# A change to a kernel

A Trainium2 kernel in Tile. Each change is traced through the code before it is run; then its result is given, and at the end why.

## The inputs

From the reference program:

~~~python
D_MODEL = 1024
BATCH = 1
SEQ = 512
DEPTH = 1
DEC_BATCH = 1
DEC_SEQ = 1024
PAST_LEN = 128
CONV_WIDTH = D_MODEL
CONV_KERNEL = 31
CONV_PAD = CONV_KERNEL // 2
SGU_WIDTH = D_MODEL
SGU_GROUPS = 8
SGU_GROUP_DIM = SGU_WIDTH // SGU_GROUPS
CHUNK = 128
RMS_EPS = 1e-6
LN_EPS = 1e-5
IN_COLS_LIST = [CONV_WIDTH, CONV_WIDTH, CONV_WIDTH, SGU_WIDTH, SGU_WIDTH, SGU_WIDTH, D_MODEL, D_MODEL]
IN_COLS = int(sum(IN_COLS_LIST))
IN_SPLITS = [int(v) for v in np.cumsum(IN_COLS_LIST)[:-1]]
kernel_name = "hybrid_conv_sgu_gated_encoder"
_first_inputs = setup_inputs
_narrow_inputs = setup_inputs
~~~

The reference program's inputs, by name, type and shape:

~~~text
x_prompt: float32 [1, 512, 1024]
x_sample: float32 [1, 1024, 1024]
c_prompt: float32 [1, 1024]
c_sample: float32 [1, 1024]
w_ada: float32 [1, 1024, 3072]
b_ada: float32 [1, 3072]
g_pre: float32 [1, 1024]
w_in: float32 [1, 1024, 8192]
conv_w: float32 [1, 31, 1024]
conv_b: float32 [1, 1024]
conv_ln_g: float32 [1, 1024]
conv_ln_b: float32 [1, 1024]
conv_proj: float32 [1, 1024, 1024]
sgu_ln_g: float32 [1, 1024]
sgu_ln_b: float32 [1, 1024]
sgu_ws: float32 [1, 8, 128, 128]
sgu_bs: float32 [1, 8, 128]
sgu_proj: float32 [1, 1024, 1024]
w_out: float32 [1, 1024, 1024]
g_post: float32 [1, 1024]
~~~

## The kernel

This version passes the check below. Parts that the changes do not touch are left out, as marked.

~~~python
from contextlib import ExitStack
import concourse.bass as bass
import concourse.tile as tile
from concourse import mybir
from concourse._compat import with_exitstack
F32 = mybir.dt.float32
F32R = mybir.dt.float32r
I32 = mybir.dt.int32
AF = mybir.ActivationFunctionType
ALU = mybir.AluOpType
P = 128
D = 1024
NK = 8
T = 512
KW = 31
PAD = 15
RMS_EPS = 1e-6
LN_EPS = 1e-5
WKW = T + 32
# ... lines 20 to 26 left out
LAG = 1.0
PLAIN = 5.25
PROD = PLAIN / 2
LEAD_LOAD = 4 * PLAIN
LEAD_SPLIT = 2.4 * PLAIN
class Step:
    def __init__(self, mm, a1=None, d1=None, a2=None, d2=None, pre=None, dur=PLAIN, need=None, act=0.6):
        self.mm, self.a1, self.d1, self.a2, self.d2, self.pre = mm, a1, d1, a2, d2, pre
# ... lines 35 to 42 stand in the diff
        self.j, self.i, self.k = j, i, 0
class Act:
    def __init__(self, a, b):
        self.t = [a, b]
    def hi(self, k):
        return self.t[k // 4][:, 0, k % 4, :]
    def lo(self, k):
        return self.t[k // 4][:, 1, k % 4, :]
@with_exitstack
def layer_kernel(ctx: ExitStack, tc, x_p, x_s, xt_p, xt_a, xt_b, par, w_blk, w_v, cproj, sproj, w_out, w_ada, w_gate, wsT, bs,
                 b_gate, g_post, y_p, y_s):
    nc = tc.nc
    cst = ctx.enter_context(tc.tile_pool(name="cst", bufs=1))
    s16 = ctx.enter_context(tc.tile_pool(name="s16", bufs=7))
    c8p = ctx.enter_context(tc.tile_pool(name="c8p", bufs=1))
    ring = ctx.enter_context(tc.tile_pool(name="ring", bufs=4))
    tp = ctx.enter_context(tc.tile_pool(name="tp", bufs=1))
# ... lines 60 to 70 stand in the diff
        return s16.tile([P, NK, T], F32, tag="s", name="S")
    def opnd():
        return s16.tile([P, 2, 4, T], F32R, tag="s", name="A")
    def c8():
        return c8p.tile([P, 4160], F32, tag="c8", name="c8")
    def new_act():
        return Act(opnd(), opnd())
# ... lines 78 to 83 left out
    clk = {"pe": 0.0, "dve": 0.0, "act": 0.0}
    def dv(cost, fn):
        fn()
        clk["dve"] += cost
    def dwait(t):
        clk["dve"] = max(clk["dve"], t)
    def ac(cost, fn):
        fn()
        clk["act"] = max(clk["act"], clk["dve"] + 0.1) + cost
        return clk["act"] + 0.15
    def until(t):
        while clk["dve"] < t:
            yield "wait"
    def load(dst, src):
        SP.dma_start(dst, src)
        return clk["dve"] + 5.0
# ... lines 100 to 133 left out
    GP.affine_select(out=ident, in_=ones, pattern=[[1, P]], compare_op=ALU.is_equal, fill=0.0,
                     base=0, channel_multiplier=-1)
# ... lines 136 to 141 left out
    steps = []
    starts = []
    ev = {}
    def at(t, kind, fn):
        ev.setdefault((t, kind), []).append(fn)
    def raw_tile():
        return ring.tile([P, D], F32, tag="raw", name="raw")
    def part_tile(n):
        return ring.tile([P, D], F32R, tag=n, name=n)
    live = {"raw": 0}
# ... lines 152 to 158 left out
    def unit_load(u):
        if u.raw is None:
            u.raw = raw_get(u.src)
    def load_some(s):
        while loadq and loadq[0][0] <= s and live["raw"] < 4:
            unit_load(loadq.pop(0)[1])
# ... lines 165 to 172 stand in the diff
            u.hi = part_tile("hi")
# ... lines 174 to 189 stand in the diff
    pe_items = []
    def poll(now):
        for it in list(pe_items):
# ... lines 193 to 196 left out
    def fill(t_end, n=1000):
        while clk["dve"] < t_end and n > 0 and bg:
            i = 0
            while i < len(bg):
# ... lines 201 to 203 left out
                elif r == "wait":
# ... lines 205 to 210 left out
    def force(gen, done):
        while not done():
            r = next(gen, None)
            if r is None:
                if gen in bg:
                    bg.remove(gen)
                assert done(), "the job ended early"
                return
            if r == "wait":
                clk["dve"] += 0.3
                poll(clk["dve"])
    class Tile:
        pass
    def pe_later(lag, cost, fn):
        box = {}
        def go(now):
            box["b"] = fn()
            box["t"] = now
        pe_items.append((clk["dve"] + lag, cost, go))
        return box
    def ready(box):
        while "b" not in box or clk["dve"] < box["t"] + 0.3:
            yield "wait"
    def parts(src):
        hi, lo = wk(dt=F32R), wk(dt=F32R)
        yield from until(ac(0.53, lambda: S.copy(hi, src)))
        dv(0.62, lambda: V.tensor_sub(lo, src, hi.bitcast(F32)))
        yield "op"
        return hi, lo
# ... lines 240 to 246 stand in the diff
        box = pe_later(LAG, 0.43, go)
        yield from ready(box)
        return box["b"]
    def sum_squares(get):
        q, sq, done = [], {}, {}
        def add(j):
            dwait(done[j])
            dv(0.62, lambda: V.tensor_add(q[j % 2], q[j % 2], sq.pop(j)))
# ... lines 255 to 269 left out
    def rstd_bcast(q, eps):
        b = yield from bcast_mean(q)
        v, y, tt, uu = wk(), wk(), wk(), wk()
        dv(0.62, lambda: V.tensor_scalar(v, b, eps, None, op0=ALU.add))
        yield "op"
        for c, f in rsqrt_ops(y, v, tt, uu, 0.73, 0.47):
            dv(c, f)
            yield "op"
        return y
# ... lines 279 to 285 stand in the diff
            while free and nxt < NK and nxt in t.hglu:
# ... lines 287 to 295 stand in the diff
                continue
            ch = active[0]
            if len(active) > 1 and ch is last:
                ch = active[1]
            win = hgs[ch.i][:, ch.k:ch.k + w]
            wt = prm[:, PC["conv_w"] + ch.j * KW + ch.k:PC["conv_w"] + ch.j * KW + ch.k + 1]
            acc = ch.acc
            if ch.k == 0:
                b = pc("conv_b", ch.j)
                dv(0.1 + 0.5 * w / 1000, lambda: V.tensor_scalar(acc, win, wt, b, op0=ALU.mult, op1=ALU.add))
            else:
                dv(0.13 + w / 960 + (0 if ch is not last else 0.12),
                   lambda: V.scalar_tensor_tensor(acc, in0=win, scalar=wt, in1=acc, op0=ALU.mult, op1=ALU.add))
            last = ch
            ch.k += 1
            if ch.k == KW:
                active.remove(ch)
                free.append(ch.i)
                out(ch.j, acc)
            yield "op"
    def ln_gen(t, acc):
# ... lines 317 to 328 left out
        s_ = yield from tree(lambda j: acc[j])
# ... lines 330 to 357 left out
    def mm_rows(banks, u, act, kc, rows=range(4)):
# ... lines 359 to 371 left out
    def mm_prod(dst, wh, wl, a, first, last):
        wh3 = wh.rearrange("p (k c) -> p k c", k=4)
        wl3 = wl.rearrange("p (k c) -> p k c", k=4)
        for k in range(4):
            hi, lo = a[:, 0, k, :], a[:, 1, k, :]
            st, sp = first and k == 0, last and k == 3
            PE.matmul(dst, lhsT=wh3[:, k, :], rhs=hi, start=st, stop=False, skip_group_check=True)
            PE.matmul(dst, lhsT=wh3[:, k, :], rhs=lo, start=False, stop=False, skip_group_check=True)
            PE.matmul(dst, lhsT=wl3[:, k, :], rhs=hi, start=False, stop=sp, skip_group_check=True)
    def add_step(st, *units):
# ... lines 382 to 389 stand in the diff
            box[0] = b
        st = add_step(Step(mm, a1, d1, a2, d2, pre, need=need), u)
        def quarter(b, wh, wl, q):
            box[0] = b
            mm_quarter(b, wh, wl, act(), q)
        st.quarter = quarter
        return st
    def split_act(act, k, src):
        hi, lo = act.hi(k), act.lo(k)
        def a():
            S.copy(hi, src["f"])
# ... lines 401 to 403 left out
    def put(dst, src):
        SP.dma_start(dst, src)
    def steps_v(t, need=None):
        for h in range(2):
# ... lines 408 to 416 stand in the diff
                        t.v = t.v_home()
                        t.bn = smp.tile([P, 4, 12], F32, tag="bn", name="bn", bufs=1)
                    for i in range(4):
                        S.activation(t.v[:, i, h * T:(h + 1) * T], banks[i], AF.Gelu_apprx_tanh)
                def d1(h=h):
                    for i in range(4):
                        dv(0.65, lambda: V.bn_stats(out=t.bn[:, i, h * 6:h * 6 + 6], in_=t.v[:, i, h * T:(h + 1) * T]))
                def d2(h=h):
# ... lines 425 to 432 left out
                    for i in range(4):
                        dv(0.65, lambda: V.tensor_scalar(t.v[:, i, :], t.v[:, i, :], mv[:, i, 0:1], r[:, i:i + 1],
                                                         op0=ALU.subtract, op1=ALU.mult))
                    if t.after_v:
                        t.after_v()
                last = kc == 3
# ... lines 439 to 445 stand in the diff
        return m
    def mix_out(mx, m, g):
        V.scalar_tensor_tensor(
            mx.rearrange("p (i q) -> p i q", i=4), in0=m.rearrange("p (i q) -> p i q", i=4),
            scalar=pc("sln_g", g), in1=bias_t[:, g:g + 1, :].to_broadcast([P, 4, P]),
            op0=ALU.mult, op1=ALU.add)
    def mul_m(t, co, b, s_, mB, src):
        f = wk()
        dv(0.66, lambda: V.tensor_mul(f, b, s_))
        dv(0.7, lambda: V.tensor_add(f, f, mB))
        src["f"] = f
    def steps_o(t, final, on_end=None):
        for h in range(2):
            banks = []
            for kc in range(4):
# ... lines 461 to 467 stand in the diff
                            for i in range(4):
                                for c in (1, 2, 3):
                                    mm_rows(banks, t.wl[c - 1], t.m, c, (i,))
                        return
                    mm_rows(banks, u, t.m, kc)
                def a1(h=h, kc=kc, banks=banks):
                    if kc == 3:
# ... lines 475 to 478 left out
                        for i in range(4):
                            S.activation(junk, banks[i], AF.Square, scale=1.0 / 32, accum_out=t.q[:, h, i:i + 1])
                def d1(h=h, kc=kc, banks=banks):
                    if kc == 3:
                        if h == 1 and final:
                            out_last(t, banks)
                            return
                        c = slice(h * T, h * T + T)
                        for i in range(4):
# ... lines 488 to 494 stand in the diff
                        t.o_begun = True
                    st.extra = start
# ... lines 497 to 500 left out
    def out_rstd(t, i0, n):
# ... lines 502 to 527 left out
    def prompt_steps(t):
        for j in range(NK):
            bv, bg_, st = {}, {}, {}
            def a1(st=st, bg_=bg_):
                st["s"] = wk()
                S.activation(st["s"], bg_[0], AF.Sigmoid)
            def d1(j=j, st=st, bv=bv):
                h = st["s"]
                dv(0.62, lambda: V.tensor_mul(h, bv[0], h))
# ... lines 537 to 544 stand in the diff
            def a1(g=g, b=b):
                if g == 0:
                    t.u = slot()
                S.activation(t.u[:, g, :], b[0], AF.Gelu_apprx_tanh)
            col_step(t, w_blk[24 + g], lambda: t.h, a1=a1, box=b)
        for g in range(NK):
            b, st, src = {}, {}, {}
            def pre(g=g, st=st):
                st["m"] = mix_mm(t, g)
                return 1.1
            def a1(b=b, st=st):
                st["z"] = wk()
                S.activation(st["z"], b[0], AF.Silu)
            def d1(g=g, st=st, src=src):
                if g == 0:
                    t.hB = new_act()
                mx = wk()
# ... lines 562 to 566 left out
            def a2(g=g, src=src):
                split_act(t.hB, g, src)[0]()
            def d2(g=g, src=src):
# ... lines 570 to 572 left out
        def gB(co):
            b = {}
            def a1():
# ... lines 576 to 578 left out
        def pB(co):
            b = {}
            def d1():
                if co == 0:
                    t.mB = slot()
                s_ = sg.pop(co)
# ... lines 585 to 587 left out
        for co in range(1, NK):
# ... lines 589 to 591 left out
        def gA(co):
            b = {}
            def a1():
# ... lines 595 to 598 left out
        def Z(j):
            b, st, src = {}, {}, {}
            def a1():
# ... lines 602 to 608 left out
            def d1():
# ... lines 610 to 613 left out
            def a2():
                split_act(t.hA, j, src)[0]()
            def d2():
                split_act(t.hA, j, src)[1]()
            col_step(t, w_blk[16 + j], lambda: t.h, a1=a1, d1=d1, a2=a2, d2=d2, box=b)
        for co in range(NK):
# ... lines 620 to 623 left out
        for co in range(NK):
            b, src = {}, {}
            def d1(co=co, b=b, src=src):
# ... lines 627 to 629 left out
            def a2(co=co, src=src):
                split_act(t.m, co, src)[0]()
            def d2(co=co, src=src):
                split_act(t.m, co, src)[1]()
            col_step(t, cproj[co], lambda: t.hA, d1=d1, a2=a2, d2=d2, box=b)
        steps_o(t, False)
    def prompt_conv(t):
        c = c8()
        hgs = [c[:, i * WKW:i * WKW + T + 2 * PAD] for i in range(3)]
        for h in hgs:
            dv(0.08, lambda: V.memset(h[:, 0:PAD], 0.0))
# ... lines 641 to 648 stand in the diff
    halves = (sa, sb)
    A = {}
    ud = {}
    s4d = {}
    def norm_gen(t):
        tiles = {}
        def fetch(j):
            if j < NK:
                x = wk()
                tiles[j] = (x, load(x, t.xt[:, j, :]))
# ... lines 659 to 668 left out
    def plain_gen(t, c, keep, place=lambda: True):
        tiles, acts = {}, {}
        def fetch(k):
            if k < 4:
                x = wk()
                tiles[k] = (x, load(x, t.xt[:, 4 * c + k, :]))
        def lo(k):
            kg = 4 * c + k
            x, t1 = acts.pop(k)
            yield from until(t1)
            dv(0.68, lambda: V.scalar_tensor_tensor(
                o[:, 1, k, :], in0=x, scalar=s_t[:, 1, kg:kg + 1], in1=o[:, 0, k, :].bitcast(F32),
                op0=ALU.add, op1=ALU.subtract))
            yield "op"
        while not place():
            yield "wait"
# ... lines 685 to 703 left out
    done = set()
    def norms():
# ... lines 706 to 708 left out
    def prep1():
        while "norms" not in done:
            yield "wait"
# ... lines 712 to 714 left out
    def prep2():
        while (1, 1) not in done:
            yield "wait"
        yield from plain_gen(sb, 0, done)
        while not t0.out_done:
            yield "wait"
        o = {n: opnd() for n in ("S3", "S2", "S1")}
        A.update(o)
        tiles = {}
        def fetch(k):
            if k < 4:
                r = {}
                for h, c in ((0, 0), (1, 0), (1, 1), (0, 1)):
                    x = wk()
                    r[h, c] = (x, load(x, ud[h, 4 * c + k]))
                tiles[k] = r
        fetch(0)
        for k in range(4):
# ... lines 733 to 741 left out
            def lo_(n, src, bias, t1):
                hi, lo = o[n][:, 0, k, :], o[n][:, 1, k, :]
                yield from until(t1)
                if bias is None:
                    dv(0.65, lambda: V.tensor_sub(lo, src, hi.bitcast(F32)))
                else:
                    dv(0.68, lambda: V.scalar_tensor_tensor(lo, in0=src, scalar=bias, in1=hi.bitcast(F32),
                                                            op0=ALU.add, op1=ALU.subtract))
                yield "op"
# ... lines 751 to 763 left out
    def prep3():
        while "S" not in done:
            yield "wait"
# ... lines 767 to 772 left out
        t1 = {}
# ... lines 774 to 784 left out
    def mix_gen(t):
# ... lines 786 to 790 left out
        for g in range(NK):
            ask(g + 1)
            box = boxes.pop(g)
            yield from ready(box)
            mx = wk()
# ... lines 796 to 798 left out
        t.mixed = True
    pairs = []
    def pair(src1, src2, finish):
        u1, u2 = Unit(src1, len(steps)), Unit(src2, len(steps))
        w = {}
        st = {}
        i0 = len(steps)
        def half(tl, i):
            return tl[:, i * T:(i + 1) * T]
        def prod(name, wt, i, opn, first, last, a1=None, d1=None, a2=None, need=None, act=0.6):
            def mm():
                if first:
                    st[name] = bank()
                mm_prod(st[name], half(w[wt][0], i), half(w[wt][1], i), A[opn], first, last)
            s_ = add_step(Step(mm, a1, d1, a2, dur=PROD, need=need, act=act))
            return s_
        def snap(name, of):
            def a1():
# ... lines 817 to 826 left out
            dv(0.68, lambda: V.tensor_add(st["u2"], st["Z"], st["u2"]))
# ... lines 828 to 835 left out
        prod("Y", "a", 1, (0, 1), True, True, d1=d_c11, a2=lambda: finish("C11", st), act=0.0)
        prod("X", "b", 0, "S2", False, False, a1=snap("u2", "X"), d1=times("C11"), need="S")
        prod("Z", "b", 1, "S1", True, False, a1=snap("s5", "Z"))
        prod("X", "c", 0, "S3", False, False, a1=snap("u3", "X"), d1=d_c22, a2=lambda: finish("C22", st))
        prod("Z", "c", 1, "S4", False, True, d1=d_c12, a2=lambda: finish("C12", st), need="S4", act=0.0)
        steps[-1].d2 = times("C22")
        prod("X", "d", 0, (1, 1), False, True, a1=lambda: finish("C21", st),
             d1=times("C12", "C21") or (lambda: finish("end", st)))
# ... lines 844 to 901 stand in the diff
        outs[name, h, j] = d
        put(d, src)
    def pair_func(name, func, j):
        def finish(what, st):
            if what in ("C11", "C22", "C12"):
                h, jj = {"C11": (0, j), "C12": (0, j + 1), "C22": (1, j + 1)}[what]
                x = st[what]
                S.activation(x, x, func)
                clk["act"] = max(clk["act"], clk["dve"]) + 0.6
                spill(name, h, jj, x)
            elif what == "C21":
                x = wk()
                S.activation(x, st["X"], func)
                spill(name, 1, j, x)
        return finish
    def pair_mul(name, func, other, j):
        box = {}
        where = {"C11": (0, j), "C12": (0, j + 1), "C22": (1, j + 1), "C21": (1, j)}
        def ask(what):
            x = wk()
            SP.dma_start(x, outs.pop((other,) + where[what]))
            box[where[what]] = x
        def finish(what, st):
            if what in ("C11", "C22", "C12"):
                x = st[what]
                S.activation(x, x, func)
                clk["act"] = max(clk["act"], clk["dve"]) + 0.6
                box[what] = x
            elif what == "C21":
                x = wk()
                S.activation(x, st["X"], func)
                box[what] = x
        def mul(what):
            x, o = box.pop(what), box.pop(where[what])
            dv(0.66, lambda: V.tensor_mul(x, x, o))
            spill(name, *where[what], x)
        finish.mul, finish.ask = mul, ask
        return finish
    def pair_glu(j):
        def finish(what, st):
# ... lines 942 to 945 left out
            elif what == "end":
                d = scratch(D)
                dv(0.66, lambda: V.tensor_mul(st["C12"], st["C12"], st["C11"]))
                put(d[:, 0:T], st["C12"])
                dv(0.66, lambda: V.tensor_mul(st["C22"], st["X"], st["C22"]))
                put(d[:, T:D], st["C22"])
                sm.hglu[j] = d
        return finish
    sm = Tile()
    sm.hglu = {}
    accd = {}
# ... lines 957 to 975 stand in the diff
        tt = 0
        for j in range(NK):
            tt = load(t.acc[j], accd[j][:, t.half * T:(t.half + 1) * T])
        yield from until(tt + 4.0)
        yield from ln_gen(t, t.acc)
        zs = {}
        def fetch(j):
# ... lines 983 to 1042 stand in the diff
            SP.dma_start(x, outs[name, t.half, co])
            t.gates[name, co] = x
    def post_B(t):
        for co in range(NK):
            b = {}
            def d1(co=co, b=b):
                if co == 0:
# ... lines 1050 to 1056 stand in the diff
            b, src = {}, {}
            def d1(co=co, b=b, src=src):
                if co == 0:
                    t.m = new_act()
                mul_m(t, co, b[0], t.gates.pop(("gA", co)), t.mB[:, co, :], src)
            def a2(co=co, src=src):
# ... lines 1063 to 1069 stand in the diff
    t0.v_home, t0.after_v = (lambda: tok(slot())), None
# ... lines 1071 to 1083 stand in the diff
        return tok(c8()[:, 0:NK * T].rearrange("p (k d) -> p k d", k=NK))
    def v_home_b():
        force(sa.mix, lambda: sa.mixed)
        return v_home()
    sa.v_home, sb.v_home = v_home, v_home_b
    def after(t):
        def go():
            start_bg(t, "mix", mix_then(t), first=True)
        return go
# ... lines 1093 to 1100 stand in the diff
        def both():
            if old:
                old()
            fn()
        steps[s].extra = both
    prompt_steps(t0)
    o_end = len(steps)
    p1, p2, p3 = prep1(), prep2(), prep3()
    also(t0.z_end - 1, lambda: bg.append(p1))
    also(o_end - 1, lambda: bg.append(p2))
    steps_v(sa, need=[(p1, (0, 0)), (p1, (0, 1))])
    steps_v(sb, need=[(p1, (1, 1)), (p2, (1, 0))])
    also(len(steps) - 1, lambda: bg.insert(0, p3))
# ... lines 1114 to 1146 stand in the diff
        if isinstance(need, str):
            if need == "S":
                force(p1, lambda: (1, 1) in done)
            force(gens[need], lambda: need in done)
        elif isinstance(need, list):
# ... lines 1152 to 1164 stand in the diff
        tstart.append(tt)
        tt += st.dur + (1.1 if st.pre else 0.0)
    def when(use, lead):
        s = use
        while s > 0 and tstart[s] > tstart[use] - lead:
            s -= 1
        return s
    NH = 7
    for s, st in enumerate(steps):
        for u in getattr(st, "units", ()):
# ... lines 1175 to 1188 stand in the diff
    def h_hi(t, k):
        S.activation(t.h.hi(k), t.x[k], AF.Identity, bias=s_t[:, t.g, k:k + 1])
    def h_lo(t, k):
        V.scalar_tensor_tensor(t.h.lo(k), in0=t.x[k], scalar=s_t[:, t.g, k:k + 1], in1=t.h.hi(k).bitcast(F32),
                               op0=ALU.add, op1=ALU.subtract)
    x0 = slot()
    for h in range(2):
        SP.dma_start(x0[:, 4 * h:4 * h + 4, :], t0.xt[:, 4 * h:4 * h + 4, :])
    t0.x = [x0[:, k, :] for k in range(NK)]
    raw = {}
# ... lines 1199 to 1206 left out
    def item_load(i):
# ... lines 1208 to 1211 left out
        live["raw"] += 1
        for c in range(4):
            q, j = divmod(4 * i + c, NH)
            SP.dma_start(qraw[i][:, 256 * c:256 * c + 256], steps[j].units[0].src[:, 256 * q:256 * q + 256])
    def item_split(i):
# ... lines 1217 to 1223 stand in the diff
        S.copy(qhi[i], qraw[i])
        V.tensor_sub(qlo[i], qraw[i], qhi[i].bitcast(F32))
        live["raw"] -= 1
# ... lines 1227 to 1229 left out
    for g in range(4):
        ada_load(0, g)
    item_load(1)
# ... lines 1233 to 1239 stand in the diff
    sc4 = smp.tile([P, NK, 4], F32, tag="sc4", name="sc4", bufs=1)
    sc4r = smp.tile([P, NK, 4], F32R, tag="sc4r", name="sc4r", bufs=1)
    V.memset(sc4, 0.0)
    S.activation(sc, cs, AF.Silu)
    S.copy(sc4[:, :, 0:2], sc)
    S.copy(sc4r[:, :, 0:2], sc)
# ... lines 1246 to 1261 left out
    t0.h = new_act()
    ast = new_act()
    mrow = {}
    def mod_split(q, g):
        a = ast.t[g // 2]
        ks = slice(2 * (g % 2), 2 * (g % 2) + 2)
        S.copy(a[:, 0, ks, :], raw[q, g])
# ... lines 1269 to 1275 stand in the diff
                PE.matmul(b, lhsT=sc4[:, k, :], rhs=raw[q, g][:, k - 2 * g, :], start=(k == 0), stop=(k == NK - 1))
            else:
                PE.matmul(b, lhsT=sc4r[:, k, :], rhs=ast.hi(k), start=(k == 0), stop=False)
                PE.matmul(b, lhsT=sc4r[:, k, :], rhs=ast.lo(k), start=False, stop=(k == NK - 1))
        if g == 3:
            r = wk()
            S.copy(r[0:4, :], b)
# ... lines 1283 to 1289 stand in the diff
        mtg = smp.tile([P, 2, 2, 2], F32, tag="mtg", name="mtg")
        S.copy(mts.rearrange("p m k f -> p (m k f)"), mt[:, 0:16])
        ks = slice(2 * q, 2 * q + 2)
        V.tensor_tensor(out=mtg, in0=mts[:, :, :, 0:2], in1=mts[:, :, :, 2:4], op=ALU.add)
        for g in range(2):
            V.tensor_tensor(out=s_t[:, g, ks], in0=mtg[:, 0, :, g], in1=p8("b_sh")[:, ks], op=ALU.add)
            V.tensor_tensor(out=a_t[:, g, ks], in0=mtg[:, 1, :, g], in1=bsc1[:, ks], op=ALU.add)
# ... lines 1297 to 1306 left out
    V.tensor_scalar(v0, b_ss, RMS_EPS, None, op0=ALU.add)
# ... lines 1308 to 1312 left out
    ubank = {}
    for q in range(4):
        for j in range(NH):
# ... lines 1316 to 1321 left out
            if j < 4 and q + 2 < 4:
                ada_load(q + 2, j)
            if j < 2 and q + 1 < 4:
# ... lines 1325 to 1331 stand in the diff
            if j in (1, 2) and q + 1 < 4:
                mod_mm(q + 1, 2 * j - 2)
                mod_mm(q + 1, 2 * j - 1)
# ... lines 1335 to 1343 left out
    V.tensor_tensor(out=s2_t, in0=s_t[:, 1, 0:4], in1=s_t[:, 1, 4:8], op=ALU.add)
    bsb = tp.tile([P, D], F32, tag="T34", name="bsb")
    SP.dma_start(wsT_t, wsT)
    SP.dma_start(bsb, bs.to_broadcast([P, D]))
    def bias_gen():
        for h in range(2):
            def go(h=h):
# ... lines 1351 to 1357 stand in the diff
                dv(0.25, lambda: V.scalar_tensor_tensor(
                    bias_t[:, gi, :], in0=box["b"][:, i * P:(i + 1) * P], scalar=pc("sln_b", gi),
                    in1=bsb[:, gi * P:(gi + 1) * P], op0=ALU.mult, op1=ALU.add))
                yield "op"
    def gate_gen():
        G[0] = tp.tile([P, D], F32, tag="T12", name="G0")
        for c in range(2):
# ... lines 1365 to 1382 left out
            for g in range(2):
# ... lines 1384 to 1388 left out
                if g == 1:
                    gd[c] = scratch(T)
                    put(gd[c], o)
                yield "op"
    def early():
        while not t0.taps:
            yield "wait"
        yield from gate_gen()
        yield from norms()
# ... lines 1398 to 1404 stand in the diff
        evs.setdefault((max(s, NH), kind), []).extend((s, f) for f in fns)
    def events(s, kind):
        for _, f in sorted(evs.pop((s, kind), []), key=lambda e: e[0]):
            f()
    for s in range(NH, n + 1):
        p = steps[s - 1]
        st = steps[s] if s < n else None
# ... lines 1412 to 1424 left out
        if p.d1:
            dwait(pe0 + 0.7)
            p.d1()
        if p.a2:
            p.a2()
            clk["act"] = max(clk["act"], clk["dve"]) + 0.6
# ... lines 1431 to 1437 stand in the diff
            if clk["dve"] > t_need and clk["dve"] > clk["pe"] - st.dur:
                clk["pe"] = clk["dve"] + st.dur
                pe1 = clk["pe"]
            st.mm()
        load_some(s)
        if st is not None and st.extra:
# ... lines 1444 to 1452 left out
def _layout(np, i):
# ... lines 1454 to 1458 left out
    def halves(w):
# ... lines 1460 to 1469 left out
    out = dict(
        x_p=f["x_prompt"][0], x_s=f["x_sample"][0], par=par,
        xt_p=chan(f["x_prompt"][0]), xt_a=chan(f["x_sample"][0][:512]), xt_b=chan(f["x_sample"][0][512:]),
        w_blk=blocks(w_in), w_v=halves(w_in[:, 4096:5120]),
        cproj=blocks(f["conv_proj"][0]), sproj=blocks(f["sgu_proj"][0]), w_out=halves(f["w_out"][0]),
# ... lines 1475 to 1481 left out
def kernel(**inputs):
# ... lines 1483 to 1490 left out
    for name in _INS:
        a = lay[name]
        arrays[f"in_{name}_dram"] = a
        args.append(nc.dram_tensor(f"in_{name}_dram", a.shape, _mybir.dt.from_np(a.dtype), kind="ExternalInput").ap())
    for i, (shape, dtype) in enumerate(_OUTS):
        dt = _mybir.dt.from_np(_np.dtype(dtype))
        args.append(nc.dram_tensor(f"out_{i}_dram", shape, dt, kind="ExternalOutput").ap())
# ... lines 1498 to 1502 left out
~~~

## The check

Each version is built for the chip and then run in the instruction-level simulator with its race detector on. The run must end, and the outputs must be finite and agree with the reference within bounds. A version can fail by a data race, a semaphore race, a deadlock, NaN or inf, wrong values, a read of memory that it has not written, or a refusal by the build. The simulator fills memory that was never written with NaN and refuses most reads of bytes that still belong to an earlier tile. Tile gives a tile its slot at its first write; tiles of one tag take their slots in the order in which the code first writes them, while other ready work may be reordered; a deadlock over slots is found when the kernel is built. The race detector takes semaphore waits and drains, with what follows from them, as order. Queue order serves between TensorE's matmuls and transposes, except in the row-tile case below; on another engine it does not order a compute instruction's write after an earlier compute instruction's read, whatever the distance. It also counts as data races, when nothing orders them, two engines on one PSUM bank and 32-partition quadrant, reads included; two matmuls from different row tiles of one tiling mode into one bank and quadrant; and two Pool instructions in which different Q7 cores both read or both write the same 16 partitions, the cores being counted from each operand's start partition. A wait on an engine's compute instruction covers its earlier compute instructions. Most reads of SBUF or PSUM bytes last written under another tensor's name are refused, padding included.

## Change 1, to the kernel above

~~~diff
--- before.py
+++ after.py
@@ -35,8 +35,8 @@
         self.dur, self.need, self.act = dur, need, act
         self.extra = None
 class Unit:
-    def __init__(self, src, first, by_dma=True):
-        self.src, self.first, self.by_dma = src, first, by_dma
+    def __init__(self, src, first):
+        self.src, self.first = src, first
         self.raw = self.hi = self.lo = None
 class Chain:
     def __init__(self, j, i):
@@ -60,11 +60,19 @@
     wkp = ctx.enter_context(tc.tile_pool(name="wkp", bufs=11))
     smp = ctx.enter_context(tc.tile_pool(name="smp", bufs=3))
     dr = ctx.enter_context(tc.tile_pool(name="dr", bufs=1, space=bass.MemoryType.DRAM))
-    ps = ctx.enter_context(tc.tile_pool(name="ps", bufs=8, space=bass.MemoryType.PSUM))
+    ps = ctx.enter_context(tc.tile_pool(name="ps", bufs=4, space=bass.MemoryType.PSUM))
+    pd = ctx.enter_context(tc.tile_pool(name="pd", bufs=2, space=bass.MemoryType.PSUM))
     ctx.enter_context(tc.manual_schedule())
     V, S, PE, SP, GP = nc.vector, nc.scalar, nc.tensor, nc.sync, nc.gpsimd
     def bank():
         return ps.tile([P, T], F32, tag="b", name="b")
+    def double():
+        return pd.tile([P, 2 * T], F32, tag="b2", name="b2")
+    def four(more):
+        if not more:
+            return [bank() for _ in range(4)]
+        d = [double(), double()]
+        return [d[i // 2][:, (i % 2) * T:(i % 2) * T + T] for i in range(4)]
     def wk(n=T, dt=F32):
         return wkp.tile([P, T], dt, tag="wk", name="wk")[:, :n]
     def slot():
@@ -165,8 +173,8 @@
     def have(u):
         while u.raw is None:
             unit_load(loadq.pop(0)[1])
-    def lo_by_dma(lo, src):
-        GP.dma_start(lo.bitcast(F32), src, accum_op=ALU.add)
+    def rest(lo, x, hi):
+        GP.tensor_tensor(out=lo, in0=x, in1=hi.bitcast(F32), op=ALU.subtract)
     def unit_act(u):
         if u.hi is None:
             have(u)
@@ -174,16 +182,7 @@
             u.lo = part_tile("lo")
             S.copy(u.hi, u.raw)
             clk["act"] += 0.96
-            if u.by_dma:
-                S.activation(u.lo, u.raw, AF.Copy, scale=-1.0)
-                clk["act"] += 0.96
-                lo_by_dma(u.lo, u.raw)
-                u.raw = True
-                live["raw"] -= 1
-    def unit_dve(u):
-        if not u.by_dma and u.raw is not True:
-            r, h, w = u.raw, u.hi, u.lo
-            dv(1.14, lambda: V.tensor_sub(w, r, h.bitcast(F32)))
+            rest(u.lo, u.raw, u.hi)
             u.raw = True
             live["raw"] -= 1
     bg = []
@@ -240,7 +239,7 @@
     def bcast_mean(src):
         hi, lo = yield from parts(src)
         def go():
-            b = bank()
+            b = double()[:, 0:T]
             PE.matmul(b, lhsT=onemr, rhs=hi, start=True, stop=False)
             PE.matmul(b, lhsT=onemr, rhs=lo, start=False, stop=True)
             return b
@@ -279,7 +278,7 @@
     def start_bg(t, name, gen, first=False):
         setattr(t, name, gen)
         bg.insert(0, gen) if first else bg.append(gen)
-    def conv_gen(t, w, hgs, accs, out, ok=lambda j: 0.0):
+    def conv_gen(t, w, hgs, out):
         free, fetched, active = list(range(len(hgs))), [], []
         nxt, last = 0, None
         while nxt < NK or fetched or active:
@@ -287,9 +286,9 @@
                 i = free.pop(0)
                 fetched.append((Chain(nxt, i), load(hgs[i][:, PAD:PAD + w], t.hglu.pop(nxt))))
                 nxt += 1
-            while fetched and len(active) < 2 and max(fetched[0][1], ok(fetched[0][0].j)) <= clk["dve"]:
+            while fetched and len(active) < 2 and fetched[0][1] <= clk["dve"]:
                 ch = fetched.pop(0)[0]
-                ch.acc = accs(ch.j)
+                ch.acc = double()[:, 0:w]
                 active.append(ch)
             if not active:
                 yield "wait"
@@ -382,8 +381,8 @@
         steps.append(st)
         st.units = units
         return st
-    def col_step(t, src, act, a1=None, d1=None, d2=None, a2=None, pre=None, box=None, need=None, by_dma=True):
-        u = Unit(src, len(steps), by_dma)
+    def col_step(t, src, act, a1=None, d1=None, d2=None, a2=None, pre=None, box=None, need=None):
+        u = Unit(src, len(steps))
         def mm():
             b = bank()
             mm_cols(b, u, act())
@@ -408,9 +407,9 @@
             banks = []
             for kc in range(4):
                 u = Unit(w_v[h, kc], len(steps))
-                def mm(u=u, kc=kc, banks=banks):
+                def mm(u=u, h=h, kc=kc, banks=banks):
                     if kc == 0:
-                        banks[:] = [bank() for _ in range(4)]
+                        banks[:] = four(h == 1 and t is not t0)
                     mm_rows(banks, u, t.operand(), kc)
                 def a1(h=h, banks=banks):
                     if h == 0:
@@ -439,7 +438,7 @@
                 add_step(Step(mm, a1 if last else None, d1 if last else None, None, d2 if last else None,
                               act=2.2 if last else 0.0, need=need if h == 0 and kc == 0 else None), u)
     def mix_mm(t, g):
-        m = bank()
+        m = bank() if t is t0 else double()[:, 0:T]
         for i in range(4):
             PE.matmul(m[:, i * P:(i + 1) * P], lhsT=t.v[:, i, g * P:(g + 1) * P], rhs=wsT_t[:, g, :],
                       start=True, stop=True)
@@ -461,7 +460,7 @@
                 u = Unit(w_out[h, kc], len(steps))
                 def mm(u=u, h=h, kc=kc, banks=banks):
                     if kc == 0:
-                        banks[:] = [bank() for _ in range(4)]
+                        banks[:] = four(h == 1)
                     if final and h == 1 and kc >= 1:
                         t.wl.append(u)
                         if kc == 3:
@@ -488,7 +487,8 @@
                             dv(0.6, lambda: V.tensor_mul(t.o[:, i, c], banks[i], G[t.g][:, c]))
                         if h == 1:
                             bg.insert(0, out_gen(t))
-                st = add_step(Step(mm, a1, d1, act=2.3 if kc == 3 else 0.0), u)
+                st = add_step(Step(mm, a1, d1, act=2.3 if kc == 3 else 0.0,
+                                   need="norms" if t is t0 and h == 1 and kc == 0 else None), u)
                 if h == 0 and kc == 0:
                     def start():
                         out_load(t)
@@ -537,8 +537,8 @@
                 d = scratch(T)
                 put(d, h)
                 t.hglu[j] = d
-            col_step(t, w_blk[j], lambda: t.h, box=bv, by_dma=False)
-            col_step(t, w_blk[8 + j], lambda: t.h, box=bg_, a1=a1, d1=d1, by_dma=(j > 4))
+            col_step(t, w_blk[j], lambda: t.h, box=bv)
+            col_step(t, w_blk[8 + j], lambda: t.h, box=bg_, a1=a1, d1=d1)
         steps_v(t)
         for g in range(NK):
             b = {}
@@ -641,8 +641,9 @@
             dv(0.08, lambda: V.memset(h[:, PAD + T:], 0.0))
         a = slot()
         t.acc = [a[:, j, :] for j in range(NK)]
-        yield "op"
-        yield from conv_gen(t, T, hgs, lambda j: t.acc[j], lambda j, acc: None)
+        while not t.begun:
+            yield "wait"
+        yield from conv_gen(t, T, hgs, lambda j, acc: ac(0.53, lambda: S.copy(t.acc[j], acc)))
         t.taps = True
         yield from ln_gen(t, t.acc)
     sa, sb = Tile(), Tile()
@@ -844,58 +845,50 @@
         if ask:
             for i, what in ((1, ("C11",)), (3, ("C22",)), (4, ("C12", "C21"))):
                 steps[i0 + i].extra = lambda what=what: [ask(x) for x in what]
+        def gsub(o, x, y):
+            GP.tensor_tensor(out=o, in0=x, in1=y, op=ALU.subtract)
         def t12():
+            have(u1)
             have(u2)
             t_ = tp.tile([P, D], F32, tag="T12", name="T12")
             w["t12"] = t_
-            dv(0.65, lambda: V.tensor_sub(half(t_, 1), half(u2.raw, 0), half(u1.raw, 0)))
-            dv(0.65, lambda: V.tensor_sub(half(t_, 0), half(u2.raw, 1), half(t_, 1)))
+            gsub(half(t_, 1), half(u2.raw, 0), half(u1.raw, 0))
+            gsub(half(t_, 0), half(u2.raw, 1), half(t_, 1))
         def t34():
             t_ = tp.tile([P, D], F32, tag="T34", name="T34")
             w["t34"] = t_
-            dv(0.65, lambda: V.tensor_sub(half(t_, 0), half(u2.raw, 1), half(u2.raw, 0)))
-            dv(0.65, lambda: V.tensor_sub(half(t_, 1), half(u1.raw, 1), half(w["t12"], 0)))
+            gsub(half(t_, 0), half(u2.raw, 1), half(u2.raw, 0))
+            gsub(half(t_, 1), half(u1.raw, 1), half(w["t12"], 0))
             u1.raw = True
             live["raw"] -= 1
-        def neg(lo, src):
-            S.activation(lo, src, AF.Copy, scale=-1.0)
+        def both(n, x):
+            hi, lo = part_tile("hi"), part_tile("lo")
+            w[n] = (hi, lo)
+            S.copy(hi, x)
+            rest(lo, x, hi)
+            clk["act"] += 0.96
         def act_a():
-            have(u1)
-            hi, lo = part_tile("hi"), part_tile("lo")
-            w["a"] = (hi, lo)
-            S.copy(hi, u1.raw)
-            clk["act"] += 0.96
-        def dve_a():
-            hi, lo = w["a"]
-            dv(1.14, lambda: V.tensor_sub(lo, u1.raw, hi.bitcast(F32)))
+            both("a", u1.raw)
         def act_b():
-            hi, lo = part_tile("hi"), part_tile("lo")
-            w["b"] = (hi, lo)
-            neg(lo, w["t12"])
-            lo_by_dma(lo, w["t12"])
-            S.copy(hi, w["t12"])
-            clk["act"] += 1.92
+            both("b", w["t12"])
         def act_c():
             hi, lo = part_tile("hi"), part_tile("lo")
             w["c"] = (hi, lo)
             for i, s_ in ((0, half(w["t34"], 0)), (1, half(u2.raw, 1))):
-                neg(half(lo, i), s_)
-                lo_by_dma(half(lo, i), s_)
                 S.copy(half(hi, i), s_)
-            clk["act"] += 2.2
+                rest(half(lo, i), s_, half(hi, i))
+            clk["act"] += 1.1
             u2.raw = True
             live["raw"] -= 1
         def act_d():
             hi, lo = part_tile("hi"), part_tile("lo")
             w["d"] = (hi, lo)
             s_ = half(w["t34"], 1)
-            neg(half(lo, 0), s_)
-            lo_by_dma(half(lo, 0), s_)
             S.copy(half(hi, 0), s_)
-            clk["act"] += 1.1
-        pairs.append((i0, (u1, u2), ((i0, 5 * PROD, act_a), (i0 + 2, 5 * PROD, act_b),
-                                     (i0 + 4, 5 * PROD, act_c), (i0 + 6, 5 * PROD, act_d)),
-                      ((i0, 5 * PROD, t12), (i0, 5 * PROD, dve_a), (i0, 3 * PROD, t34))))
+            rest(half(lo, 0), s_, half(hi, 0))
+            clk["act"] += 0.55
+        pairs.append((i0, (u1, u2), ((i0, 5 * PROD, t12), (i0, 5 * PROD, act_a), (i0, 3 * PROD, t34),
+                                     (i0 + 2, 5 * PROD, act_b), (i0 + 4, 5 * PROD, act_c), (i0 + 6, 5 * PROD, act_d))))
     outs = {}
     def spill(name, h, j, src):
         d = scratch(T)
@@ -957,19 +950,20 @@
     def sample_conv():
         c = c8()
         W2 = D + 2 * PAD
-        hgs = [c[:, i * W2:(i + 1) * W2] for i in range(2)]
+        hgs = [c[:, i * W2:(i + 1) * W2] for i in range(3)]
         for h in hgs:
             dv(0.08, lambda: V.memset(h[:, 0:PAD], 0.0))
             dv(0.08, lambda: V.memset(h[:, PAD + D:], 0.0))
-        accs = [c[:, 2 * W2 + i * D:2 * W2 + (i + 1) * D] for i in range(2)]
-        free = [0.0, 0.0]
         def out(j, acc):
             accd[j] = scratch(D)
-            put(accd[j], acc)
-            free[j % 2] = clk["dve"] + 4.0
+            for i in range(2):
+                x = wk()
+                ac(0.53, lambda: S.copy(x, acc[:, i * T:(i + 1) * T]))
+                put(accd[j][:, i * T:(i + 1) * T], x)
         yield "op"
-        yield from conv_gen(sm, D, hgs, lambda j: accs[j % 2], out, lambda j: free[j % 2])
-        yield from late_ln(sa)
+        yield from conv_gen(sm, D, hgs, out)
+        for t in halves:
+            yield from late_ln(t)
     def late_ln(t):
         a = c8()
         t.acc = [a[:, j * T:(j + 1) * T] for j in range(NK)]
@@ -983,60 +977,50 @@
             if j < NK:
                 z = wk()
                 zs[j] = (z, load(z, outs["z", t.half, j]))
-        while ("z", t.half, NK - 1) not in outs or not t.hA_ok():
+        while ("z", t.half, NK - 1) not in outs:
             yield "wait"
         fetch(0)
-        fetch(1)
-        t.hA = new_act()
-        ready_, kept = {}, {}
+        ready_ = {}
         def silu(j):
             if j < NK:
                 ac_ = t.acc[j]
                 ready_[j] = ac(0.7, lambda: S.activation(ac_, ac_, AF.Silu, bias=pc("cln_b", j), scale=pc("cln_g", j)))
-        def lo_(j):
-            z, t1 = kept.pop(j)
-            yield from until(t1)
-            dv(0.62, lambda: V.tensor_sub(t.hA.lo(j), z, t.hA.hi(j).bitcast(F32)))
-            yield "op"
         silu(0)
         for j in range(NK):
-            fetch(j + 2)
+            fetch(j + 1)
             silu(j + 1)
             z, tt = zs.pop(j)
             yield from until(max(tt, ready_[j]))
             dv(0.62, lambda: V.tensor_mul(z, z, t.acc[j]))
-            kept[j] = (z, ac(0.53, lambda: S.copy(t.hA.hi(j), z)))
+            spill("hA", t.half, j, z)
             yield "op"
-            if j > 0:
-                yield from lo_(j - 1)
-        yield from lo_(NK - 1)
-        t.hA_done = True
-        if t is sa:
-            sb.conv = late_ln(sb)
-            bg.append(sb.conv)
-    def hB_gen(t):
-        xs = {}
+    def act_gen(t, name):
+        xs, kept = {}, {}
         def fetch(j):
             if j < NK:
                 x = wk()
-                xs[j] = (x, load(x, outs["hB", t.half, j]))
-        fetch(0)
-        fetch(1)
-        t.hB = new_act()
-        kept = {}
+                xs[j] = (x, load(x, outs[name, t.half, j]))
+        while (name, t.half, NK - 1) not in outs:
+            yield "wait"
+        for j in range(4):
+            fetch(j)
+        while not t.ok[name]():
+            yield "wait"
+        o = new_act()
+        t.acts[name] = o
         for j in range(NK + 1):
-            fetch(j + 2)
+            fetch(j + 4)
             if j < NK:
                 x, tt = xs.pop(j)
                 yield from until(tt)
-                kept[j] = (x, ac(0.53, lambda: S.copy(t.hB.hi(j), x)))
+                kept[j] = (x, ac(0.53, lambda: S.copy(o.hi(j), x)))
                 yield "op"
             if j > 0:
                 x, t1 = kept.pop(j - 1)
                 yield from until(t1)
-                dv(0.62, lambda: V.tensor_sub(t.hB.lo(j - 1), x, t.hB.hi(j - 1).bitcast(F32)))
+                dv(0.62, lambda: V.tensor_sub(o.lo(j - 1), x, o.hi(j - 1).bitcast(F32)))
                 yield "op"
-        t.hB_done = True
+        t.done.add(name)
     def gate_fetch(name, t, co):
         if co < NK:
             x = wk()
@@ -1050,7 +1034,7 @@
                     t.mB = slot()
                 s_ = t.gates.pop(("gB", co))
                 dv(0.62, lambda: V.tensor_mul(t.mB[:, co, :], b[0], s_))
-            st = col_step(t, sproj[co], lambda: t.hB, d1=d1, box=b, need=("hB", t) if co == 0 else None)
+            st = col_step(t, sproj[co], lambda: t.acts["hB"], d1=d1, box=b, need=("hB", t) if co == 0 else None)
             st.extra = lambda co=co: [gate_fetch("gB", t, c) for c in ((0, 1) if co == 0 else (co + 1,))]
     def post_A(t):
         for co in range(NK):
@@ -1063,7 +1047,7 @@
                 split_act(t.m, co, src)[0]()
             def d2(co=co, src=src):
                 split_act(t.m, co, src)[1]()
-            st = col_step(t, cproj[co], lambda: t.hA, d1=d1, a2=a2, d2=d2, box=b, need=("hA", t) if co == 0 else None)
+            st = col_step(t, cproj[co], lambda: t.acts["hA"], d1=d1, a2=a2, d2=d2, box=b, need=("hA", t) if co == 0 else None)
             st.extra = lambda co=co: [gate_fetch("gA", t, c) for c in ((0, 1) if co == 0 else (co + 1,))]
     t0 = Tile()
     t0.g, t0.xin, t0.xt, t0.yout = 0, x_p, xt_p, y_p
@@ -1071,13 +1055,13 @@
     for i, (t, xt) in enumerate(((sa, xt_a), (sb, xt_b))):
         t.half, t.g, t.xt = i, 1, xt
         t.xin, t.yout = x_s[i * T:(i + 1) * T], y_s[i * T:(i + 1) * T]
-        t.gates, t.hB_done, t.hA_done, t.mixed = {}, False, False, False
+        t.gates, t.acts, t.done, t.ok, t.gens, t.mixed = {}, {}, set(), {}, {}, False
     for t in (t0, sa, sb):
         t.hglu, t.xn, t.wl, t.o_begun, t.out_done = {}, 0, [], False, False
     t0.operand = lambda: t0.h
     sa.operand = lambda: Act(A[0, 0], A[0, 1])
     sb.operand = lambda: Act(A[1, 0], A[1, 1])
-    t0.taps = False
+    t0.taps = t0.begun = False
     G = {}
     gd = {}
     def v_home():
@@ -1093,8 +1077,8 @@
     def mix_then(t):
         yield from mix_gen(t)
         if t is sb:
-            sa.conv = sample_conv()
-            bg.append(sa.conv)
+            sm.conv = sample_conv()
+            bg.append(sm.conv)
     sa.after_v, sb.after_v = after(sa), after(sb)
     def also(s, fn):
         old = steps[s].extra
@@ -1114,33 +1098,39 @@
     gens = {"S": p2, "S4": p3}
     for j in range(NK):
         pair(w_blk[j], w_blk[8 + j], pair_glu(j))
-    for name, b0, fin in (("gB", 56, lambda j: pair_func("gB", AF.Sigmoid, j)),
-                          ("um", 24, lambda j: pair_mul("um", AF.Gelu_apprx_tanh, "mx", j)),
+    for name, b0, fin in (("um", 24, lambda j: pair_mul("um", AF.Gelu_apprx_tanh, "mx", j)),
                           ("hB", 40, lambda j: pair_mul("hB", AF.Silu, "um", j)),
                           ("z", 16, lambda j: pair_func("z", AF.Silu, j)),
+                          ("gB", 56, lambda j: pair_func("gB", AF.Sigmoid, j)),
                           ("gA", 48, lambda j: pair_func("gA", AF.Sigmoid, j))):
         for j in range(0, NK, 2):
             pair(w_blk[b0 + j], w_blk[b0 + j + 1], fin(j))
     s_end = len(steps)
-    also(s_end - 6, lambda: start_bg(sa, "hBg", hB_gen(sa), first=True))
+    marks = set()
+    def mark(s):
+        also(s, lambda: marks.add(s))
+        return lambda: s in marks
+    def start_act(t, name):
+        t.gens[name] = act_gen(t, name)
+        bg.insert(0, t.gens[name])
+    also(s_end - 9, lambda: start_act(sa, "hB"))
+    sa.ok["hB"] = mark(s_end - 6)
     post_B(sa)
-    also(s_end, lambda: start_bg(sb, "hBg", hB_gen(sb), first=True))
+    also(s_end, lambda: start_act(sb, "hB"))
+    sb.ok["hB"] = sa.ok["hA"] = lambda: True
     post_B(sb)
+    also(s_end + NK, lambda: start_act(sa, "hA"))
     def load_g1():
         G[1] = tp.tile([P, D], F32, tag="T12", name="G1")
         for c in range(2):
             SP.dma_start(G[1][:, c * T:(c + 1) * T], gd[c])
     also(len(steps) - NK, load_g1)
     post_A(sa)
+    also(len(steps) - 4, lambda: start_act(sb, "hA"))
     steps_o(sa, False)
     post_A(sb)
     steps_o(sb, True)
-    sa.hA_ok = lambda: sa.hBg_used
-    sa.hBg_used = False
-    def used():
-        sa.hBg_used = True
-    also(s_end, used)
-    sb.hA_ok = lambda: sa.o_begun
+    sb.ok["hA"] = lambda: sa.o_begun
     def meet(need):
         if need is None:
             return
@@ -1152,13 +1142,12 @@
             for gen, what in need:
                 force(gen, lambda: what in done)
         else:
-            kind, t = need
-            if kind == "hB":
-                force(t.hBg, lambda: t.hB_done)
-            else:
-                if t is sb:
-                    force(sa.conv, lambda: sa.hA_done)
-                force(t.conv, lambda: t.hA_done)
+            name, t = need
+            if name not in t.gens:
+                start_act(t, name)
+            if name == "hA" and (name, t.half, NK - 1) not in outs:
+                force(sm.conv, lambda: (name, t.half, NK - 1) in outs)
+            force(t.gens[name], lambda: name in t.done)
     tstart = []
     tt = 0.0
     for st in steps:
@@ -1175,14 +1164,11 @@
             if s >= NH:
                 loadq.append((when(s, LEAD_LOAD), u))
                 at(when(s, LEAD_SPLIT), "act", lambda u=u: unit_act(u))
-                at(when(s, LEAD_SPLIT), "dve", lambda u=u: unit_dve(u))
-    for i0, us, acts, dves in pairs:
+    for i0, us, acts in pairs:
         for u in us:
             loadq.append((when(i0, LEAD_LOAD + 2 * PROD), u))
         for s, lead, fn in acts:
             at(when(s, lead), "act", fn)
-        for s, lead, fn in dves:
-            at(when(s, lead), "dve", fn)
     loadq.sort(key=lambda e: e[0])
     def h_scale(t, k, y):
         V.scalar_tensor_tensor(t.x[k], in0=t.x[k], scalar=a_t[:, t.g, k:k + 1], in1=y, op0=ALU.mult, op1=ALU.mult)
@@ -1217,7 +1203,6 @@
         if i >= NG:
             u = steps[NH + i - NG].units[0]
             unit_act(u)
-            unit_dve(u)
             return
         qhi[i] = part_tile("hi")
         qlo[i] = part_tile("lo")
@@ -1233,7 +1218,9 @@
     for g in range(4):
         ada_load(1, g)
     item_load(2)
-    b_w = bank()
+    banks8 = four(True)
+    mbank = banks8[3]
+    b_w = mbank
     for i in range(12):
         PE.matmul(b_w[:, 0:P], lhsT=onem, rhs=ones, start=True, stop=True)
     cs = prm[:, PC["c"]:PC["c"] + 16].rearrange("p (k g) -> p k g", g=2)
@@ -1269,7 +1256,7 @@
         V.tensor_sub(a[:, 1, ks, :], raw[q, g], a[:, 0, ks, :].bitcast(F32))
     def mod_mm(q, g):
         if g == 0:
-            mrow[q] = bank()
+            mrow[q] = mbank
         b = mrow[q][0:4, :]
         for k in (2 * g, 2 * g + 1):
             if q == 0:
@@ -1283,7 +1270,7 @@
             mrow[q] = r
     def mod_cols(q):
         r = mrow.pop(q)
-        mt = bank()
+        mt = mbank
         for j in range(4):
             PE.transpose(mt[:, 4 * j:4 * j + 4], r[0:4, j * P:(j + 1) * P], ident[0:4, 0:4])
         mts = smp.tile([P, 2, 2, 4], F32, tag="mts", name="mts")
@@ -1325,7 +1312,7 @@
                 mod_split(q + 1, 2 * j)
                 mod_split(q + 1, 2 * j + 1)
             if q == 0:
-                ubank[j] = bank()
+                ubank[j] = bank() if j < 4 else banks8[j - 4]
             wh, wl = (w[u // 4][:, 256 * (u % 4):256 * (u % 4) + 256].rearrange("p (k c) -> p k c", k=2)
                       for w in (qhi, qlo))
             steps[j].quarter(ubank[j], wh, wl, q)
@@ -1351,7 +1338,7 @@
                 b = bank()
                 PE.matmul(b, lhsT=ones, rhs=wsT_t[:, 4 * h:4 * h + 4, :], start=True, stop=True)
                 return b
-            box = pe_later(25.0, 0.86, go)
+            box = pe_later(25.0 if h == 0 else 1.0, 0.86, go)
             yield from ready(box)
             for i in range(4):
                 gi = 4 * h + i
@@ -1398,7 +1385,11 @@
     clk["pe"] = clk["dve"] = 0.0
     bg.append(bias_gen())
     start_bg(t0, "conv", prompt_conv(t0))
-    bg.append(early())
+    def begin():
+        t0.begun = True
+    also(NH + 1, begin)
+    gens["norms"] = early()
+    bg.append(gens["norms"])
     n = len(steps)
     evs = {}
     for (s, kind), fns in ev.items():
@@ -1431,7 +1422,6 @@
         fill(pe1 - 1.5, 2)
         if p.d2:
             p.d2()
-        events(s, "dve")
         if st is not None:
             t_need = clk["dve"]
             meet(st.need)
~~~

### Trace

1. The diff, in order.
 - `Unit`, `unit_act`: `by_dma` goes; the low half comes from `rest` on Pool.
 - PSUM: `ps` 8→4 slots; new `pd`, 2 slots of [P, 1024]; `double()` and `four()`.
 - `bcast_mean`: a half of a `double`.
 - `conv_gen`: accumulates in a `double`; `out` copies to SBUF.
 - `steps_v`, `steps_o`, `mix_mm`: `double`s in part; prompt `steps_o` h=1 gets `need="norms"`.
 - `prompt_conv`: waits for `t.begun`. `pair`: T12, T34 and low parts on Pool.
 - `sample_conv`: three windows, no SBUF accumulators. `late_ln` spills `hA`; `act_gen` reloads `hA` and `hB`.
 - Pair order: `um, hB, z, gB, gA`. Startup: `banks8`, `mbank`; "dve" events go.

2. PSUM space. `ps` takes 4 × 2 KiB and `pd` 2 × 4 KiB, which is 16384 bytes per partition: all 8 banks exactly. `d[i // 2][:, (i % 2) * T:...]` starts at byte 0 or 2048, so every matmul output lies in one bank.

3. Are the Pool operands legal? `GP.tensor_tensor(out=lo, in0=x, in1=hi.bitcast(F32), ...)` has x = `u.raw`, `w["t12"]`, `t34` or halves of them, all SBUF tiles; no PSUM reaches Pool. All operands start at partition 0, so each Q7 core keeps its own 16 partitions. The removed accumulate DMA took its negated copy with it, and the new `lo` is written whole by `rest` (in `act_d`, only half 0, and `prod("X", "d", 0, ...)` reads half 0).

4. Order inside a pair. `t12` and `act_a` share the point i0 with lead 5·PROD, and `t12` is listed first, after `have(u1); have(u2)`. `act_b` falls at about i0−3, beside `t34`, and reads only T12. `act_c` at i0−1 reads T34 and `u2.raw` before it sets it True. `t34` frees `u1.raw` after `act_a` has read it. The next pair's T12 is written at i0+2, after the reads at i0−3; its T34 at i0+4, after `act_d` at i0+1. Single slots suffice.

5. Conv in PSUM. `scalar_tensor_tensor(acc, in0=win, scalar=wt, in1=acc)` has one PSUM tensor input; the Trainium skill (PSUM) allows at most one for VectorE, and requires 4-byte writes, which F32 is. With w = 1024 the operand spans both banks of the tile; the skill's errata page has multi-bank reads by one instruction. The first tap, k = 0, writes all of `acc`, so no unwritten PSUM is read. Windows: 3 × 1054 = 3162 ≤ 4160; pads 0:15 and 1039:1054 are zeroed and 15:1039 loaded. The last tap, k=30, reads 30:1054, in range.

6. Startup banks. `ubank` uses `bank()` for j = 0..3 and `banks8[0..2]` for 4..6, with `mbank = banks8[3]` for b_w, mrow and mt. Formerly 7 ubanks plus one for mrow or mt filled 8; now 4 + 4. In `mbank`, uses are consecutive: four `mod_mm`, the copy to `r`, then transposes. `start` clears only that bank. `banks8[2]` holds step 6's value, consumed with step 7's gate.

7. Can conv start while those doubles are live? Step 7's `d1` runs at s=8, before `st.mm()` and `st.extra`; `also(NH + 1, begin)` sets `begun` there. Both doubles are read before the first accumulator is written.

8. Can another `double` be demanded while the prompt conv holds two? `mix_mm` for t0 uses `bank()`, `steps_v(t0)` uses `four(False)`, `bias_gen` uses `bank()`, and `norms` waits for `t0.taps`. The first four-bank demand is `steps_o(t0)` h=1, gated by `need="norms"`. `meet` treats it as a string: `force(gens["norms"], ...)`, and `gens["norms"] = early()` is set before the loop. That closes it.

9. A lone `bank()` during a four-bank group from `ps` would block TensorE before the matmuls that end the group. `bias_gen` has lags 25.0 and 1.0, done near 30 us; `steps_v(t0)` begins at step 16, about nine steps of 5.25 after step 7, so near 47 us. `gate_gen` follows `taps`; its allocation and the forced wait for conv in `Z` are left out, but Z consumes conv results well before `steps_o`.

10. Sample phase. `steps_v(sa)` h=1 reads its doubles in `a1`, before `after_v` starts the mix. For sb, `v_home_b` forces `sa.mixed` in h=0's `a1`, before h=1's first matmul. `mix_gen` looks one ahead: two doubles, two slots. `sample_conv` starts only after sb's mix ends.

11. Could `late_ln(sb)` ask for a `bcast_mean` double between kc=0 and kc=3 of `steps_o(sa)` h=1? That would deadlock, as TensorE would wait for banks that its later matmuls finish. No line forbids it; only the modelled clock does. Conv costs 8·31·1.2 ≈ 297 us. Glu pairs last about 147 us, the other 20 about 367 us, then `post_B` twice 84 us and `post_A(sa)` 42 us. Conv should end around the gB pairs and both norms well before. The order is deterministic at build, so ample slack decides.

12. `s16` slots, 7. At s_end−6 the first product's operand and (0,1) are past use: two for sa.hB. During `post_B(sa)`: 2+2+1 = 5. During `post_B(sb)`: sb.hB 2, two mB, sa.hA 2 = 6. During `post_A(sa)`: 2+2+1+1 = 6; sb.hA waits for `sa.o_begun`, when sa.hA has been consumed.

13. Names in DRAM. `um` pops "mx" right after glu; sb's mix is at the head of `bg` and likely finishes during 147 us of glu. `act_gen` checks `(name, t.half, NK - 1)`; `meet` forces `sm.conv` for hA. `accd[j]` is written in both halves before `late_ln` loads it.

14. `wk` has 11 slots. `act_gen` now holds four from s_end−9 while a pair holds several and a norm may hold more. The total cannot be formed: the pair and norm bodies are partly left out. This is a residual deadlock risk.

15. Weighing. Every PSUM contention has a closing line except step 11, closed only by slack, and step 14. The riskiest new access is the conv accumulator pair of doubles against `four(True)`; for the prompt `need="norms"` closes it. Data dependences are Tile's, so races are unlikely. The forecast is a pass, with a slot deadlock the likeliest failure.

Verdict before the run: it passes the check (chance of passing: 70 in 100).

### Result

The version passed the check. It also gave the right result on a Trainium2 chip.

## Why change 1 passed

A near version deadlocked:

~~~text
DeadlockException: Deadlock detected!
Tile b_1064 (needed by I-1065, InstMatmult from kernel.py::1339) is waiting for a slot of tag 'b' (without tag= or offset=, a tile's tag is its name) of pool 'ps' (bufs=4); all of that tag's slots are held by b_1011, b_1012, b_1013, b_1014.
If the tiles on a line above must be live at the same time, raise bufs= for their tag or give some of them another tag.
  line 1488, in kernel: with _tile.TileContext(nc) as tc:
~~~

From that version to this one:

~~~diff
--- before.py
+++ after.py
@@ -1339,5 +1339,5 @@
                 PE.matmul(b, lhsT=ones, rhs=wsT_t[:, 4 * h:4 * h + 4, :], start=True, stop=True)
                 return b
-            box = pe_later(25.0, 0.86, go)
+            box = pe_later(25.0 if h == 0 else 1.0, 0.86, go)
             yield from ready(box)
             for i in range(4):
~~~

The tightest place is pool `ps` with `bufs=4`. `steps_v(t0)` takes all four slots with the first matmuls into the tiles of `[bank() for _ in range(4)]` and frees each only after the last matmul into its bank has been issued and the bank read. A lone `bank()` matmul issued inside that group before any of its banks has had its last matmul waits for a slot while the matmuls that would free one stand behind it on TensorE.

`bias_gen` is such a lone user. Its lag comes from `pe_later(25.0 if h == 0 else 1.0, 0.86, go)`: the first request falls near 25 on the modelled clock, the second a few units later. `steps_v(t0)` starts at step 16, nine steps of 5.25 after step 7, so near 47. Both requests come first.

The near version had 25.0 for both halves, which puts the second request past 50, inside the first group (four steps, about 47 to 68). Its message fits: the `InstMatmult` for `b_1064` waits on tag `b`, held by the consecutive `b_1011` to `b_1014`. Line 1339 is the matmul of `bias_gen`. The message names neither the half nor the group. The half is h=1, since the one line that differs leaves the h=0 lag as it was; that the group is the first one of `steps_v(t0)` is read from the modelled times.

The message and the code decide this, not a skill page. Only the modelled clock keeps the requests apart.

The trace in hindsight. Step 9 decided it: it names the lone `bank()` inside a four-bank group, and its figures, lags 25.0 and 1.0 against 9 × 5.25 = 47.25, hold on recount. One statement is false: step 15's "Every PSUM contention has a closing line except step 11". The contention of step 9, the one that stopped the near version, is also kept apart only by the modelled clock, and step 14 concerns `wk`, which is in SBUF. Step 8's "That closes it" rests partly on left-out lines: `force` advances only the generator it is given, so conv must already have finished, which step 9 leaves to the unprinted part of `Z`. Step 11 rests on modelled slack, step 13's mix timing on an estimate. The build and run settle the slot doubts of steps 11, 12 and 14 for this version, and the chip run agrees with step 5's two-bank accumulators.

To carry over. When a change to a kernel under `manual_schedule` cuts a PSUM pool to exactly the size of one multi-bank matmul group, check every background job that takes a single bank of that tag and compute on the kernel's modelled clock whether its matmul can be issued inside a group.
